# A change to a kernel

A Trainium2 kernel in raw Bass. Each change is traced through the code before it is run; then its result is given, and at the end why.

## The inputs

From the reference program:

~~~python
D_MODEL = 1024
BATCH = 1
SEQ = 128
DEPTH = 1
DEC_BATCH = 1
DEC_SEQ = 512
PAST_LEN = 128
GRID_W = 64
EPS = 1e-6
HY_CH = 512
HY_SHORT = 3
HY_EMB = 33
HY_FILT_HID = 64
HY_MIN_DECAY = math.log(1e-2) / 1.5
HY_MAX_DECAY = math.log(1e-2) / 0.3
GLA_HEADS = 4
GLA_DK = 64
GLA_DV = 128
GLA_KEY = GLA_HEADS * GLA_DK
GLA_VAL = GLA_HEADS * GLA_DV
GLA_RANK = 16
GLA_GATE_NORM = 16.0
GLA_CHUNK = 64
MIX_W = HY_CH + GLA_VAL
IN_COLS = 3 * HY_CH + 2 * GLA_KEY + 2 * GLA_VAL + 2 * GLA_RANK
PEER_HEADS = 8
PEER_NKEYS = 128
PEER_EXPERTS = PEER_NKEYS * PEER_NKEYS
PEER_DQ = 256
PEER_TOPK = 16
PEER_BLOCK = 128
kernel_name = "hyena_gla_peer_diffusion_step"
~~~

The reference program's inputs, by name, type and shape:

~~~text
x_prompt: float32 [1, 128, 1024]
x_sample: float32 [1, 512, 1024]
state_gla: float32 [1, 1, 2, 4, 64, 128]
c: float32 [1, 1024]
c_ctx: float32 [1024]
w_ada: float32 [1, 1024, 6144]
b_ada: float32 [1, 6144]
norm_pre1: float32 [1, 1024]
norm_post1: float32 [1, 1024]
norm_pre2: float32 [1, 1024]
norm_post2: float32 [1, 1024]
w_in: float32 [1, 1024, 3104]
hy_conv_w: float32 [1, 3, 1536]
hy_conv_b: float32 [1, 1536]
hf_w1: float32 [1, 33, 64]
hf_b1: float32 [1, 64]
hf_w2: float32 [1, 64, 64]
hf_b2: float32 [1, 64]
hf_w3: float32 [1, 64, 1024]
hf_freq: float32 [1, 64]
hy_bias: float32 [1, 512]
gla_w2_f: float32 [1, 16, 256]
gla_b_f: float32 [1, 256]
gla_w2_b: float32 [1, 16, 256]
gla_b_b: float32 [1, 256]
gla_norm: float32 [1, 128]
w_out: float32 [1, 1024, 1024]
peer_wq: float32 [1, 1024, 2048]
peer_keys: float32 [1, 8, 2, 128, 128]
peer_u: float32 [1, 16384, 1024]
peer_v: float32 [1, 16384, 1024]
~~~

## The kernel

This version passes the check below. Parts that the changes do not touch are left out, as marked.

~~~python
import math
from contextlib import ExitStack
import numpy as np
import concourse.bass as bass
from concourse import mybir
ALU = mybir.AluOpType
ACT = mybir.ActivationFunctionType
AX_X = mybir.AxisListType.X
F32 = mybir.dt.float32
F32R = mybir.dt.float32r
U32 = mybir.dt.uint32
U16 = mybir.dt.uint16
BF16 = mybir.dt.bfloat16
P = 128
# ... lines 15 to 32 left out
PH, NKEYS, TOPK = 8, 128, 16
HP = 2 * PH
HK = PH * TOPK
# ... lines 36 to 50 left out
TD = T - P
NTD = TD // P
TU = NT - 1
TA = TD - P
BLK_A = 52
# ... lines 56 to 58 left out
BLK_C = BLK_A + NTD * NB_B
# ... lines 60 to 66 left out
NDOT = 2 * HK
# ... lines 68 to 72 left out
TURN_BANK = (BLK_A + TURN_U + 2) % 4
def dots_before(n):
    m = n - BLK_A
    if m <= U_LAST:
        return -(-HK * m // (U_LAST + 1))
    if n <= BLK_C:
        return HK + DOTS_B * (m - U_LAST - 1)
# ... lines 80 to 87 left out
def values_before(n):
    return max(0, -(-HK * (n - V_FROM) // (NBLK - V_FROM)))
# ... lines 90 to 108 left out
def bass_hybrid_layer(nc, x, cvec, w_ada, w_in, w_out, w_q, cols, hfcols, hf_w1, hf_w2, hf_w3,
# ... lines 110 to 115 left out
    with ctx:
        base = 16 * KiB + 256
        def at(name, kib, shape, dt=F32):
            return nc.alloc_sbuf_tensor_at(name, shape, dt, offset=int(base + kib * KiB))
# ... lines 120 to 130 left out
        h2hi = at("h2hi", 60, [P, KD, T], F32R)
        wring = at("wring", 80, [P, 3, KD, 512])
        x0 = at("x0", 128, [P, CT, T])
        z = at("z", 138, [P, CT, T])
        x1 = at("x1", 148, [P, CT, T])
        zt = at("zt", 148, [P, NT, 512])
        kp = at("kp", 158, [P, NT, 512])
        km = at("km", 168, [P, NT, 512])
        Yc = at("Yc", 158, [P, NT, 512])
        Yn = at("Yn", 168, [P, NT, 512])
        Kcs = at("Kcs", 178, [P, NT, 2, 512])
        dec_sb = at("dec_sb", 178, [P, NT, 512])
        fh = at("fh", 188, [HID, 2, T])
        fw3 = at("fw3", 193, [HID, 2 * HY])
        Kscr = at("Kscr", 76, [P, D])
        ytmp = at("ytmp", 70, [P, 2, 512])
        qk = at("qk", 128, [P, 4, T])
        la = at("la", 138, [P, 4, T])
        bc = at("bc", 148, [P, 4, T])
        eq = at("eq", 158, [P, 4, T])
        ek = at("ek", 168, [P, 4, T])
        keT = at("keT", 178, [P, NT, 4, 128])
        am = at("am", 138, [P, 2, 2, 512])
        s_cur = at("s_cur", 188, [P, 2, 2, 128])
        spd = at("spd", 20, [P, 2, 4, 2, 2, 128])
        o_sb = at("o_sb", 148, [P, NT, 512])
        osq = at("osq", 146, [P, HEADS, DV])
        lr_sb = at("lr_sb", 178, [LRM, T])
        mix_sb = at("mix_sb", 148, [P, NT, D])
        diag = at("diag", 168, [P, 2, 512])
        sq_scr = at("sq_scr", 172, [P, D])
        h2T = at("h2T", 128, [P, KD, T])
        scores = at("scores", 148, [P, NT, HP, NKEYS])
        keysT = at("keysT", 188, [P, HP, NKEYS])
        qbuf = at("qbuf", 28, [P, 2, T])
        qwhi = at("qwhi", 128, [P, 2, KD, 128], F32R)
        qwlo = at("qwlo", 136, [P, 2, KD, 128], F32R)
# ... lines 168 to 174 stand in the diff
        ulo = at("ulo", 104, [P, 2, KD, 128], F32R)
        aout = at("aout", 112, [P, 4, TA])
        eA = at("eA", 122, [P, RING, 128])
        eB = at("eB", 126, [P, 2, TB, 128])
        gst = at("gst", 139, [P, 2, 128, 64])
        ugat = [at(f"ugat{b}", k, [P, D]) for b, k in enumerate((0, 4, 8, 12, 134))]
        junk = at("junk", 134, [P, D])
        h2row = [at("h2row_u", 36, [P, D]), at("h2row_p", 16, [P, D])]
        h2turn = at("h2turn", 144, [P, D])
        idxs = at("idxs", 118, [P, 2, HK], U32)
        dots = at("dots", 119, [P, 2, HK])
        gate_s = at("gate_s", 120, [P, 2, HK])
        vraw = [at(f"vraw{b}", k, [P, D]) for b, k in enumerate((122, 126, 130, 28))]
        ain = [at(f"ain{b}", k, [P, R2, TA]) for b, k in enumerate((139, 96))]
        gin = [at(f"gin{b}", k, [P, NHALF, R2, THALF]) for b, k in enumerate((147, 104))]
        whi = at("whi", 155, [P, R2, TD], F32R)
        wlo = at("wlo", 163, [P, R2, TD], F32R)
        vhi = at("vhi", 171, [P, R2, D], F32R)
        vlo = at("vlo", 187, [P, R2, D], F32R)
        vgat = at("vgat", 40, [P, VSLOT, D])
        y0 = at("y0", 56, [P, D])
        x1b = at("x1b", 60, [P, NT, D])
        yout = at("yout", 80, [P, NT, D])
        place = [203 * KiB]
        def small(name, shape, dt=F32):
            n = int(np.prod(shape[1:])) * 4
            t = nc.alloc_sbuf_tensor_at(name, shape, dt, offset=base + place[0])
            place[0] += (n + 31) // 32 * 32
            return t
        ident = small("ident", [P, 128])
        iota = small("iota", [P, 128])
        colv = small("colv", [P, C_ALL])
        mod = small("mod", [P, 6 * KD, 2])
        scale1 = small("scale1", [P, KD, 2])
        scale2 = small("scale2", [P, KD, 2])
        gcol = small("gcol", [P, 2, KD, 2])
        cs = small("cs", [P, KD, CG])
# ... lines 212 to 227 left out
        whi_qk = [at(f"whi_qk{c}", k, [P, KD, 128], F32R) for c, k in enumerate((36, 168, 172, 36))]
        whi_og = [at(f"whi_og{c}", k, [P, 2, 512], F32R) for c, k in enumerate((70, 180, 184, 36))]
# ... lines 230 to 244 left out
        selw = at("selw", 188, [P, NT, 3, HK])
        work = at("work", 140, [P, 10, HK])
# ... lines 247 to 283 left out
        unit = {u: n for n, u in enumerate(order)}
# ... lines 285 to 367 left out
        seq_dve = sem("seq_dve")
# ... lines 369 to 374 left out
        wslot = {l: n for n, l in enumerate(loads)}
# ... lines 376 to 433 left out
        topk_exp_in = sem("topk_exp_in")
# ... lines 435 to 460 left out
        assert BLK_A % 4 == 0 and BLK_C % 4 == 0 and BLK_C + 8 < NBLK and TURN_U + 1 == (NTD - 1) * NB_B - 1
# ... lines 462 to 469 left out
        def _(sp_):
# ... lines 471 to 503 left out
            small_load(gnrow[:], gnorm.rearrange("(o e) -> o e", o=1).broadcast_to([P, DV]), ld_lr)
            small_load(iota[:], iota_d, ld_lr)
# ... lines 506 to 542 left out
            loop(sp_, BLK_A // 4, step_a)
            HALF = NB_B // 2
            def store_g(c, half, part_):
                ii = slice(64 * part_, 64 * part_ + 64)
                sp_.dma_start(g_dram[bass.ds(c, 1)].rearrange("o p i t -> (o p) i t")[:, ii], gst[:, half, ii]
                              ).then_inc(g_stored[half], 16)
            def step_b(it, first):
                for b in range(NB_B):
                    n = it * NB_B + b + BLK_A
# ... lines 552 to 559 left out
                    elif b % HALF == HALF - 1:
                        half = b // HALF
                        sp_.wait_ge(gate_staged, it * 32 + 16 * (half + 1))
                        store_g(it * 2 + half, half, 0)
            loop(sp_, NTD, step_b)
            store_g(NTD * 2 - 1, 1, 1)
# ... lines 566 to 580 left out
            for n in range(BLK_C, NBLK):
# ... lines 582 to 590 left out
                if n == BLK_C + 6:
                    for b in range(2):
                        sp_.wait_ge(g_stored[b], 32 * NTD)
# ... lines 594 to 605 left out
            for n, t in enumerate([0] + list(range(1, NT))):
# ... lines 607 to 610 left out
        def _(pe):
            def rows(t):
                return slice(t * P, (t + 1) * P)
            def transposes(u, pieces):
                wait_bank_free(pe, u)
                for j, a in enumerate(pieces):
                    last = pe.transpose(bank(u, j * P, (j + 1) * P), a, ident[:])
                last.then_inc(bank_full, 1)
            def both(up, us, m, pieces, wait=None):
# ... lines 620 to 622 left out
                for j, (w, ap, as_) in enumerate(pieces):
# ... lines 624 to 656 left out
            for t in range(NT):
                for j, d in enumerate("fb"):
# ... lines 659 to 666 left out
            def spectrum(name, a_c, a_s, f0=0, f1=NT):
                for f in range(f0, f1):
                    for j, (d, a) in enumerate((("c", a_c), ("s", a_s))):
# ... lines 670 to 690 left out
            def by_column(name, m, hi, lo):
                for s in "ps":
                    wait_bank_free(pe, name + s)
                for k in range(KD):
                    for j, (w, h) in enumerate(((hi, hthi(k)), (hi, hTlo[:, k]), (lo, hthi(k)))):
# ... lines 696 to 767 left out
            def chunk_out(c):
# ... lines 769 to 773 left out
                for kt in range(2):
                    pair = bank(u, 256 * kt, 256 * kt + 256)
                    if c:
                        for j in range(2):
                            pe.matmul(pair, eq[:, 2 * j + kt, rows(c)], spd[:, j, c - 1, kt].rearrange("p x e -> p (x e)"),
# ... lines 779 to 845 left out
            def three_parts(ua, ub, whi_, wlo_):
                wait_bank_free(pe, ua)
                wait_bank_free(pe, ub)
                for k in range(KD):
                    for j, (w, h) in enumerate(((whi_, h2hi), (whi_, h2lo), (wlo_, h2hi))):
                        st, en = k == 0 and j == 0, k == KD - 1 and j == 2
                        first = pe.matmul(bank(ua, 0, TH), w[:, k, :], h[:, k, 0:TH], start=st, stop=en)
                        last = pe.matmul(bank(ub, 0, TH), w[:, k, :], h[:, k, TH:T], start=st, stop=en)
                first.then_inc(bank_full, 1)
                last.then_inc(bank_full, 1)
            pe.wait_ge(h2lo_ready, NT)
            for h in range(HP):
                pe.wait_ge(qwhi_ready, h + 1)
                pe.wait_ge(qwlo_ready, h + 1)
                three_parts(f"q{h}p", f"q{h}s", qwhi[:, h % 2], qwlo[:, h % 2])
                if h == 0:
                    for i in range(ADA_2, NADA):
                        ada_cols(i)
                else:
                    key_scores(h - 1)
                if h == 1:
                    gate_rows(1)
            key_scores(HP - 1)
            for b in range(8):
                pe.wait_ge(drained[b], len([u for u in order if unit[u] % 8 == b]))
            def first_products(n, b, first, beside=None):
                pe.wait_ge(uhi_ready, n + 1)
                pe.wait_ge(ulo_ready, n + 1)
                if not (first and b < 4):
                    pe.wait_ge(gelu_done, n - 3)
                for k in range(KD):
                    parts = ((uhi, h2hi), (uhi, h2lo), (ulo, h2hi))
                    for j, (w, h) in enumerate(parts):
                        last = pe.matmul(ps[:, b % 4, 0:TA], w[:, b % 2, k, :], h[:, k, LP:LP + TA],
                                         start=(k == 0 and j == 0), stop=(k == KD - 1 and j == 2))
                    if k == KD - 1:
                        last.then_inc(h_full, 1)
                    if beside:
                        beside(k)
            def step_a(it, first):
# ... lines 886 to 893 stand in the diff
                for j in range(3):
                    last = pe.transpose(ps[:, 6 + d % 2, j * P:(j + 1) * P], selw[:, 1 + d, j, :], ident[:])
# ... lines 896 to 902 stand in the diff
                        q = 4 * QB * b + k
                        tok = it * P + q
                        quad = q // 4
                        if q % 4 == 0 and not (first and quad < 4):
                            pe.wait_ge(gate_staged, it * 32 + quad - 3)
                        pe.wait_ge(onehot_ready, tok + 1)
                        if k == 0:
                            pe.wait_ge(onehot_j_ready, it * NB_B + b + 1)
                        o_ = ps[:, 4 + quad % 4, (q % 4) * P:(q % 4 + 1) * P]
                        pe.matmul(o_, eB[:, b % 2, k], eA[:, q % RING], start=True, stop=True).then_inc(onehot_used, 1)
                    if b == take_before:
                        pe.wait_ge(w_taken, 1)
                    first_products(it * NB_B + b + BLK_A, b, False, gate_matrix)
                    if b == turn_after:
                        pe.wait_ge(w0_ready, 1)
                        pe.wait_ge(gelu_done, BLK_A + TURN_U - 1)
                        pe.transpose(ps[:, TURN_BANK, 0:P], dots[:, 0, :], ident[:]).then_inc(w_turned, 1)
            loop(pe, NTD - 2, step_b)
            step_b(NTD - 2, False, TURN_U % NB_B)
            step_b(NTD - 1, False, take_before=(TURN_U + 2) % NB_B)
            for n in range(BLK_C, NBLK):
                first_products(n, n % 4, False)
            def second_ready(n):
                pe.wait_ge(vhi_ready, n + 1)
                pe.wait_ge(whi_ready, n + 1)
                pe.wait_ge(vlo_ready, n + 1)
                pe.wait_ge(wlo_ready, n + 1)
            def second_products(b, t, start, stop):
                for h in range(2):
                    for j, (w, v) in enumerate(((whi, vhi), (whi, vlo), (wlo, vhi))):
                        last = pe.matmul(ps[:, y_bank(t) + h, :], w[:, b, (t - 1) * P:t * P], v[:, b, h * 512:(h + 1) * 512],
                                         start=(start and j == 0), stop=(stop and j == 2))
                return last
            def step_2(it, first):
                for b in range(R2):
                    second_ready(it * R2 + b)
                    for t in range(1, NT):
                        if first and b == 0 and t == 1:
# ... lines 941 to 955 left out
        def _(dve):
            chain = [0]
            def seq(ins):
                chain[0] += 1
                ins.then_inc(seq_dve, 1)
                dve.wait_ge(seq_dve, chain[0])
            def rsqrt_mean(row, n, width, ms, rt, parts=1):
                v = stat[:, row, 0:n]
                if parts == 2:
                    seq(dve.tensor_tensor(v, v, stat[:, row, n:2 * n], ALU.add))
                dve.tensor_scalar(v, v, 1.0 / width, EPS, ALU.mult, ALU.add).then_inc(ms, 1)
# ... lines 967 to 971 left out
            dve.tensor_reduce(pick[:], ident[:].rearrange("p (g r) -> p r g", r=CG)[:, 0:2, :], AX_X, ALU.add
                              ).then_inc(const_ready, 1)
            dve.wait_ge(ld_filt, 16 * 5)
            for layer, (name, b) in enumerate((("fa", 0), ("fb", 1))):
                for s in "ps":
# ... lines 977 to 979 left out
                    dve.tensor_scalar(ft[:, 0, c0:c1], bank(u, 0, c1 - c0)[0:HID], hfc[:, b:b + 1], hfc[:, 2:3],
                                      ALU.add, ALU.mult).then_inc(drain_of(u), 1)
                for s in "ps":
                    wait_drained(dve, f"{name}_{s}")
                seq(dve.tensor_scalar(ft[:, 1], ft[:, 0], 1 / (2 * math.pi), MAGIC, ALU.mult, ALU.add))
                seq(dve.tensor_scalar(ft[:, 1], ft[:, 1], MAGIC, -2 * math.pi, ALU.subtract, ALU.mult))
                seq(dve.tensor_tensor(ft[:, 0], ft[:, 0], ft[:, 1], ALU.add))
                dve.tensor_scalar(ft[:, 0], ft[:, 0], PI, -PI, ALU.min, ALU.max).then_inc(f_arg, 1)
                dve.wait_ge(f_sin, layer + 1)
            def modulation(i):
# ... lines 990 to 992 left out
                dve.tensor_tensor(mod[:, 4 * i:4 * i + 4, :], seq_pair,
                                  colv[:, C_BADA + 4 * i:C_BADA + 4 * i + 4].unsqueeze(2).broadcast_to([P, 4, 2]),
                                  ALU.add).then_inc(drain_of(u), 1)
# ... lines 996 to 999 left out
            for t in range(NT):
                for j, d in enumerate("fb"):
# ... lines 1002 to 1007 left out
                dve.tensor_tensor(kp[:, t], ytmp[:, 0], ytmp[:, 1], ALU.add)
                dve.tensor_tensor(km[:, t], ytmp[:, 0], ytmp[:, 1], ALU.subtract).then_inc(kpm_ready, 1)
# ... lines 1010 to 1016 left out
            def modulated(dst, c, g):
                seq(dve.scalar_tensor_tensor(dst[:], mod[:, c:c + KD, :], 1.0,
                                             colv[:, g:g + KD].unsqueeze(2).broadcast_to([P, KD, 2]), ALU.add, ALU.mult))
            modulated(scale1, KD, C_PRE1)
            for h in range(2):
                u = f"tr1_p{h}"
                wait_unit(dve, u)
                for j in range(4):
                    k = 4 * h + j
                    last = dve.tensor_scalar(hT[:, k, 0:LP], bank(u, j * P, (j + 1) * P), scale1[:, k, 0:1],
                                             mod[:, k, 0:1], ALU.mult, ALU.add)
                last.then_inc(drain_of(u), 1)
            for k in range(KD):
                u = f"tr1_{k}"
                wait_unit(dve, u)
                dve.tensor_scalar(hT[:, k, LP:T], bank(u), scale1[:, k, 1:2], mod[:, k, 1:2],
                                  ALU.mult, ALU.add).then_inc(drain_of(u), 1)
            for k in range(KD):
                dve.wait_ge(hhi_ready, k + 1)
                dve.tensor_tensor(hTlo[:, k], hT[:, k], hthi(k).bitcast(F32), ALU.subtract).then_inc(hlo_ready, 1)
            def hy_low(g):
# ... lines 1038 to 1040 left out
                dve.tensor_tensor(hy_piece_of(wtile_lo(l), g), hy_piece_of(wtile(l), g), hy_piece_hi(g).bitcast(F32),
                                  ALU.subtract).then_inc(hylo_ready, 1)
            def qk_low(c):
# ... lines 1044 to 1046 left out
                dve.tensor_tensor(piece_chunk(wtile_lo(l), c), piece_chunk(wtile(l), c), whi_qk[c][:].bitcast(F32),
                                  ALU.subtract).then_inc(qklo_ready, 1)
            def og_low(p):
# ... lines 1050 to 1052 left out
                dve.tensor_tensor(piece_pair(wtile_lo(l), p), piece_pair(wtile(l), p), whi_og[p][:].bitcast(F32),
                                  ALU.subtract).then_inc(oglo_ready, 1)
# ... lines 1055 to 1057 left out
            for c in range(3 * CT):
                dst = (x0, x1, z)[c // CT]
                hy_low(c + HY_AHEAD)
                for s in "ps":
# ... lines 1062 to 1069 left out
                    for c0, c1, w in conv_rows(s):
                        d_, p_ = rows_of(c0, c1, w)
                        last = dve.scalar_tensor_tensor(d_[:, :, 1:w], p_[:, :, 0:w - 1], colv[:, cw:cw + 1],
                                                        d_[:, :, 1:w], ALU.mult, ALU.add)
                    seq(last)
                    cw = C_CW + 2 * 3 * CT + c
                    for c0, c1, w in conv_rows(s):
                        d_, p_ = rows_of(c0, c1, w)
                        last = dve.scalar_tensor_tensor(d_[:, :, 0:w - 1], p_[:, :, 1:w], colv[:, cw:cw + 1],
                                                        d_[:, :, 0:w - 1], ALU.mult, ALU.add)
# ... lines 1080 to 1087 left out
            dve.tensor_tensor(w_lr_lo[:], w_lr[:], w_lr_hi[:].bitcast(F32), ALU.subtract).then_inc(lrlo_ready, 1)
            for f in range(NT):
# ... lines 1090 to 1096 left out
                seq(dve.tensor_tensor(Yc[:, f], ytmp[:, 0], ytmp[:, 1], ALU.subtract))
# ... lines 1098 to 1101 left out
                dve.tensor_tensor(Yn[:, f], ytmp[:, 0], ytmp[:, 1], ALU.add).then_inc(y_ready, 1)
                dve.wait_ge(y_ready, f + 1)
            n = 0
            for c in range(CT):
                for s in "ps":
# ... lines 1107 to 1109 left out
                    dve.scalar_tensor_tensor(ytmp[:, n % 2, 0:c1 - c0], z[:, c, c0:c1], colv[:, C_HB + c:C_HB + c + 1],
                                             bank(u, 0, c1 - c0), ALU.mult, ALU.add).then_inc(drain_of(u), 1)
# ... lines 1112 to 1117 left out
            for j in range(4):
                for s in "ps":
# ... lines 1120 to 1123 left out
                    dve.tensor_scalar(eq[:, j, c0:c1], bank(u, 0, c1 - c0), b, None, ALU.add)
                    dve.tensor_scalar(la[:, j, c0:c1], bank(u, 0, c1 - c0), b, 0.0, ALU.add, ALU.min
# ... lines 1126 to 1128 left out
            dve.scalar_tensor_tensor(eq[:], la[:], -2.0, eq[:], ALU.mult, ALU.add).then_inc(ax_ready, 1)
# ... lines 1130 to 1133 left out
            seq(dve.tensor_tensor(la[:], la[:], eq[:], ALU.subtract))
            ones_b = ones_m[:, 0:P]
            for j in range(4):
                for c in range(NT):
# ... lines 1138 to 1140 left out
                    last = dve.tensor_tensor_scan(dst, ones_b, src, 0.0, ALU.mult, ALU.add)
# ... lines 1142 to 1148 left out
            for j in range(4):
                last = dve.tensor_tensor(bc4[:, j], bc4[:, j], hbend[:, j].unsqueeze(2).broadcast_to([P, NT, P]), ALU.subtract)
# ... lines 1151 to 1163 left out
            def er_of(r, j, c):
                return er[r, 2 * j:2 * j + 2, c].unsqueeze(2).broadcast_to([r.stop - r.start, 2, P])
# ... lines 1166 to 1171 left out
            for c, d in KV_ORDER:
# ... lines 1173 to 1177 left out
                for h in range(2):
                    r = slice(64 * h, 64 * h + 64)
                    kv = bank(u)[r].rearrange("p (k x e) -> p k x e", k=2, x=2)[:, :, h, :]
                    if c:
                        last = dve.tensor_tensor(s_cur[r, j], kv, spd[r, j, c - 1, :, h], ALU.add)
# ... lines 1183 to 1192 left out
            for c in range(NT):
                if c >= 2:
                    wait_unit(dve, f"o{c - 2}")
                for x in range(2):
                    u = f"at{c}{x}"
                    wait_unit(dve, u)
                    for j in range(2):
                        last = dve.tensor_tensor(am[:, c % 2, j].rearrange("p (k x t) -> p k x t", x=2, t=P)[:, :, x],
                                                 bank(u, 256 * j, 256 * j + 256).rearrange("p (k t) -> p k t", t=P),
                                                 mask[:, j].unsqueeze(1).broadcast_to([P, 2, P]), ALU.mult)
# ... lines 1203 to 1205 left out
                dve.tensor_tensor(am[:, c % 2, 0], am[:, c % 2, 0], am[:, c % 2, 1], ALU.add).then_inc(am_ready, 1)
# ... lines 1207 to 1210 left out
            def gate_diagonals(g):
                c, w = ((2 * KD, C_POST1), (5 * KD, C_POST2))[g]
                seq(dve.tensor_tensor(gcol[:, g], mod[:, c:c + KD, :],
                                      colv[:, w:w + KD].unsqueeze(2).broadcast_to([P, KD, 2]), ALU.mult))
                for n in range(4):
# ... lines 1216 to 1220 left out
                    dve.tensor_tensor(diag[:, n % 2].rearrange("p (k n) -> p k n", n=P),
                                      ident[:].unsqueeze(1).broadcast_to([P, 4, P]),
                                      gcol[:, g, 4 * h:4 * h + 4, s].unsqueeze(2).broadcast_to([P, 4, P]),
# ... lines 1224 to 1234 left out
            for c in range(NT):
                seq(dve.tensor_tensor(o_sb[:, c].rearrange("p (h e) -> p h e", e=DV), o_sb[:, c].rearrange("p (h e) -> p h e", e=DV),
                                      stat[:, 1, 4 * c:4 * c + 4].unsqueeze(2).broadcast_to([P, HEADS, DV]), ALU.mult))
# ... lines 1238 to 1240 left out
            def rsqrt_of(v, ms, rt, n):
                dve.tensor_scalar(v, v, 1.0 / D, EPS, ALU.mult, ALU.add).then_inc(ms, 1)
                dve.wait_ge(rt, n)
                seq(dve.reciprocal(v, v))
            def mixed(t):
                dve.wait_ge(mix_ssq, t + 1)
                v = stat[:, 2, t:t + 1]
                seq(dve.tensor_tensor(v, stat[:, 2, 8 + 2 * t:9 + 2 * t], stat[:, 2, 9 + 2 * t:10 + 2 * t], ALU.add))
                rsqrt_of(v, mix_ms, mix_rt, t + 1)
                seq(dve.scalar_tensor_tensor(mix_sb[:, t], mix_sb[:, t], v, g1row[:, seq_of(t)], ALU.mult, ALU.mult))
                dve.tensor_tensor(x_sb[:, t], x_sb[:, t], mix_sb[:, t], ALU.add).then_inc(x1_ready, 1)
# ... lines 1252 to 1255 left out
            def turned(t):
                s = seq_of(t)
                for h in range(2):
                    u = f"tr2_{t}{h}"
                    wait_unit(dve, u)
                    for j in range(4):
                        k = 4 * h + j
                        last = dve.tensor_scalar(h2T[:, k, t * P:(t + 1) * P], bank(u, j * P, (j + 1) * P), scale2[:, k, s:s + 1],
                                                 mod[:, 3 * KD + k, s:s + 1], ALU.mult, ALU.add)
# ... lines 1265 to 1270 left out
            dve.tensor_tensor(h2lo[:, :, TU * P:T], h2T[:, :, TU * P:T], h2hi[:, :, TU * P:T].bitcast(F32), ALU.subtract
# ... lines 1272 to 1274 left out
            dve.tensor_tensor(qwlo[:, 0], wtile(("q", 0))[:, :, 0:P], qwhi[:, 0].bitcast(F32), ALU.subtract).then_inc(qwlo_ready, 1)
# ... lines 1276 to 1282 left out
                seq(dve.match_replace(srep[:], v_[:, 0:8], s_, NEG))
                dve.max_index(i_[:, 0:8], v_[:, 0:8], s_)
                seq(dve.max(v_[:, 8:16], srep[:]))
                seq(dve.max_index(i_[:, 8:16], v_[:, 8:16], srep[:]))
            best = work[:, 0]
            pos = work[:, 1].bitcast(U32)
            def best_experts(t):
                val4 = sval[:, t].rearrange("p (h w) k -> p h w k", w=2)
                seq(dve.tensor_copy(itopf[:], sidx[:, t]))
                off = 0
                for a0, na, nb in CAND:
                    last = dve.tensor_tensor(cand[:, :, off:off + na * nb].rearrange("p h (a b) -> p h a b", b=nb),
                                             val4[:, :, 0, a0:a0 + na].unsqueeze(3).broadcast_to([P, PH, na, nb]),
                                             val4[:, :, 1, 0:nb].unsqueeze(2).broadcast_to([P, PH, na, nb]), ALU.add)
                    off += na * nb
                seq(last)
                for h in range(PH):
                    c_ = cand[:, h]
                    b0, b1 = best[:, 16 * h:16 * h + 8], best[:, 16 * h + 8:16 * h + 16]
                    seq(dve.max(b0, c_))
                    seq(dve.match_replace(crep[:], b0, c_, NEG))
                    dve.max_index(pos[:, 16 * h:16 * h + 8], b0, c_)
                    seq(dve.max(b1, crep[:]))
                    seq(dve.max_index(pos[:, 16 * h + 8:16 * h + 16], b1, crep[:]))
                bv = best.rearrange("p (h k) -> p h k", k=TOPK)
                seq(dve.tensor_tensor(selw[:, t, 2].rearrange("p (h k) -> p h k", k=TOPK), bv,
                                      bv[:, :, 0:1].broadcast_to([P, PH, TOPK]), ALU.subtract))
                sh = [work[:, 2 + j].bitcast(U32) for j in range(4)]
                ra, rb, tmp = work[:, 6], work[:, 7], work[:, 8]
                for j in range(4):
                    last = dve.tensor_scalar(sh[j], pos, 4 - j, None, ALU.logical_shift_right)
                seq(last)
                seq(dve.scalar_tensor_tensor(ra, sh[1], -2.0, sh[0], ALU.add, ALU.max))
                seq(dve.scalar_tensor_tensor(ra, sh[2], -8.0, ra, ALU.add, ALU.max))
                seq(dve.scalar_tensor_tensor(ra, sh[3], -24.0, ra, ALU.add, ALU.max))
                seq(dve.tensor_scalar(rb, ra, 8.0, 16.0, ALU.mult, ALU.add))
                seq(dve.scalar_tensor_tensor(rb, ra, 16.0, rb, ALU.mult, ALU.min))
# ... lines 1320 to 1333 stand in the diff
                up, us = f"sc{h}p", f"sc{h}s"
                wait_unit(dve, up)
                dve.tensor_copy(scores[:, 0, h], bank(up, 0, NKEYS)).then_inc(drain_of(up), 1)
                wait_unit(dve, us)
                dve.tensor_copy(scores[:, 1:NT, h], bank(us).rearrange("p (t n) -> p t n", n=NKEYS)).then_inc(drain_of(us), 1)
                wait_drained(dve, up)
                wait_drained(dve, us)
                for t in range(T_EARLY) if h else ():
                    best_keys(t, h - 1)
            for t in range(T_EARLY):
                best_keys(t, HP - 1)
            wait_gate_rows(1)
            for t in range(T_EARLY, NT):
                for h in range(HP):
                    best_keys(t, h)
            dve.wait_ge(h2row_ready, 1)
            for x, t in enumerate((TU, 0)):
                best_experts(t)
                seq(dve.scalar_tensor_tensor(work[:, 9], selw[:, t, 0], float(NKEYS), selw[:, t, 1], ALU.mult, ALU.add))
                dve.tensor_copy(idxs[:, x], work[:, 9]).then_inc(idx_ready, 1)
            for t in range(1, TU):
                best_experts(t)
            dve.sem_inc(topk_exp_in, 1)
            dve.wait_ge(topk_exp, 1)
            for t in range(NT):
                ev = selw[:, t, 2].rearrange("p (h k) -> p h k", k=TOPK)
                seq(dve.tensor_reduce(work[:, 2, 0:PH], ev, AX_X, ALU.add))
                seq(dve.reciprocal(work[:, 2, 0:PH], work[:, 2, 0:PH]))
                norm = work[:, 2, 0:PH].unsqueeze(2).broadcast_to([P, PH, TOPK])
                if t == 0:
                    seq(dve.tensor_tensor(gate_s[:, 1].rearrange("p (h k) -> p h k", k=TOPK), ev, norm, ALU.mult))
                elif t == TU:
                    dve.tensor_tensor(gate_s[:, 0].rearrange("p (h k) -> p h k", k=TOPK), ev, norm, ALU.mult).then_inc(sel_ready, 1)
                    dve.wait_ge(sel_ready, t)
                else:
                    dve.tensor_tensor(ev, ev, norm, ALU.mult).then_inc(sel_ready, 1)
                    dve.wait_ge(sel_ready, t)
            for d in range(NTD):
# ... lines 1372 to 1377 left out
            dve.wait_ge(ulo_ready, BLK_A + 1)
            def split_u(n, b):
                dve.wait_ge(uhi_ready, n + 1)
                dve.wait_ge(h_full, n - 1)
                dve.tensor_tensor(ulo[:, b % 2], uraw[:, b % 4], uhi[:, b % 2].bitcast(F32), ALU.subtract).then_inc(ulo_ready, 1)
            def dot(g):
                x, k = g // HK, g % HK
# ... lines 1385 to 1387 left out
                dve.tensor_tensor_reduce(ugat[g % GSLOT][:], ugat[g % GSLOT][:], h2row[x][:], 1.0, 0.0, ALU.mult, ALU.add,
# ... lines 1389 to 1392 left out
            for n in range(BLK_A, BLK_C):
                m = n - BLK_A
# ... lines 1395 to 1398 left out
                for k in range(TB):
# ... lines 1400 to 1402 left out
                    dve.tensor_scalar(eA[:, q % RING], iota[:], cols_hk[:, 0, q:q + 1], cols_hk[:, 2, q:q + 1],
                                      ALU.is_equal, ALU.mult).then_inc(onehot_ready, 1)
                    if k == 3:
                        split_u(n + 1, n + 1)
# ... lines 1407 to 1411 left out
            for n in range(BLK_C, NBLK):
                if n + 1 < NBLK:
                    split_u(n + 1, n + 1)
# ... lines 1415 to 1423 left out
            def low_parts(n):
                s = n % R2
                dve.wait_ge(vhi_ready, n + 1)
                dve.tensor_tensor(vlo[:, s], vraw[s][:], vhi[:, s].bitcast(F32), ALU.subtract).then_inc(vlo_ready, 1)
                dve.wait_ge(whi_ready, n + 1)
                dve.tensor_tensor(wlo[:, s].rearrange("p (c t) -> p c t", t=THALF), gin[n // R2 % 2][:, :, s],
                                  whi[:, s].bitcast(F32).rearrange("p (c t) -> p c t", t=THALF), ALU.subtract).then_inc(wlo_ready, 1)
            def add_value(g):
# ... lines 1432 to 1436 left out
                else:
                    dve.wait_ge(v_added, g)
                    dve.scalar_tensor_tensor(y0[:], vgat[:, s], dots[:, 1, g:g + 1], y0[:], ALU.mult, ALU.add
# ... lines 1440 to 1451 left out
            def finish(n, t):
# ... lines 1453 to 1457 left out
                dve.tensor_tensor(yout[:, t], yout[:, t], x1b[:, t], ALU.add).then_inc(y_fin, 1)
# ... lines 1459 to 1462 left out
        def _(act):
            chain = [0]
            def seq(ins):
                chain[0] += 1
                ins.then_inc(seq_act, 1)
                act.wait_ge(seq_act, chain[0])
# ... lines 1469 to 1511 left out
            def spectrum_out(f):
                for j, d in enumerate("cs"):
# ... lines 1514 to 1637 left out
            for h in range(HP):
# ... lines 1639 to 1642 left out
                for a, s in enumerate("ps"):
# ... lines 1644 to 1650 left out
            def split_u(n, b, first):
                act.wait_ge(u_landed[b % 4], n_round(n, b))
                if not (first and b < 2):
                    act.wait_ge(h_full, n - 1)
                    act.wait_ge(ulo_ready, n - 1)
                act.activation(uhi[:, b % 2], uraw[:, b % 4], ACT.Copy).then_inc(uhi_ready, 1)
            def n_round(n, b):
                return (n - b % 4) * 4 + 16
            def gelu(n, b, first):
                act.wait_ge(h_full, n + 1)
                if not first:
                    act.wait_ge(a_stored[b % 4], (n - b % 4) * 4)
                act.activation(aout[:, b % 4], ps[:, b % 4, 0:TA], ACT.Gelu_apprx_tanh).then_inc(gelu_done, 1)
            split_u(0, 0, True)
            def pair(n, b, first, first_split):
                split_u(n + 1, b + 1, first_split)
                gelu(n, b, first)
            def stage(it, b, first):
                for quad in range(QB * b, QB * b + QB):
                    act.wait_ge(onehot_used, it * P + 4 * (quad + 1))
                    half, off = quad // 16, (quad % 16) * 4
                    if quad % 16 == 0 and not first:
                        act.wait_ge(g_stored[half], it * 32)
                    act.activation(gst[:, half, :, off:off + 4], ps[:, 4 + quad % 4, :].rearrange("p (q i) -> p i q", q=4),
                                   ACT.Copy).then_inc(gate_staged, 1)
            def slot_keys(m):
                act.wait_ge(cl_drained, m // NB_B + 1)
                if m >= 2:
                    act.wait_ge(onehot_used, TB * (m - 1))
                for k in range(TB):
                    q = TB * m + k
                    last = act.activation(eB[:, m % 2, k], iota[:], ACT.Abs, bias=cols_hk[:, 1, q:q + 1], scale=-1.0)
                seq(last)
                act.activation(eB[:, m % 2], eB[:, m % 2], ACT.Relu, bias=1.0, scale=-1.0).then_inc(onehot_j_ready, 1)
            def slot_gelu(x):
                act.wait_ge(dot_done, HK * (x + 1))
                act.activation(dots[:, x], dots[:, x], ACT.Gelu_apprx_tanh).then_inc(dots_gelu, 1)
            for b in range(4):
                pair(b, b, True, b == 0)
            with act.Fori(1, BLK_A // 4 - 1) as it:
# ... lines 1691 to 1702 stand in the diff
                    split_u(n + 1, b + 1, False)
                    if n == BLK_A + GELU_U:
                        slot_gelu(0)
                    if n + 1 < BLK_C:
                        slot_keys(n + 1 - BLK_A)
                    stage(it, b, first)
                    gelu(n, b, False)
            for it in range(NTD):
                step_b(it, it == 0)
            def high_v(n):
                s = n % R2
                if n >= R2:
                    act.wait_ge(s2_used, n - R2 + 1)
                act.wait_ge(v_landed[s], 16 * (n // R2 + 1))
                act.activation(vhi[:, s], vraw[s][:], ACT.Copy).then_inc(vhi_ready, 1)
            def high_w(n):
                act.wait_ge(w_ready, n + 1)
                act.activation(whi[:, n % R2].rearrange("p (c t) -> p c t", t=THALF), gin[n // R2 % 2][:, :, n % R2], ACT.Copy
                               ).then_inc(whi_ready, 1)
            for n in range(BLK_C, NBLK):
                if n + 1 < NBLK:
                    split_u(n + 1, (n + 1) % 4, False)
                if n == NBLK - 1:
                    for b in range(R2):
                        high_v(b)
                gelu(n, n % 4, False)
            for n in range(NBLK):
                if n >= R2:
                    high_v(n)
                high_w(n)
                if n == GELU_P:
                    slot_gelu(1)
            for t in range(NT):
                if t == 0:
                    act.wait_ge(v_added, HK)
                else:
                    act.wait_ge(y_tile, t)
# ... lines 1740 to 1744 left out
        def _(pool):
# ... lines 1746 to 1749 left out
            for t in range(NT):
                wait_drained(pool, f"og{t}")
                o_ = og_sb[:, t].rearrange("p (h e) -> p h e", e=DV)
                pool.tensor_tensor(o_, o_, gnrow[:].unsqueeze(1).broadcast_to([P, HEADS, DV]), ALU.mult).then_inc(gate_ready, 1)
            for t in range(NT - 1):
                tt = slice(t * P, (t + 1) * P)
                pool.wait_ge(h2hi_ready, t + 1)
                pool.tensor_tensor(h2lo[:, :, tt], h2T[:, :, tt], h2hi[:, :, tt].bitcast(F32), ALU.subtract).then_inc(h2lo_ready, 1)
            pool.wait_ge(h2lo_ready, NT)
            for h in range(1, HP):
                l = ("q", 512 * (h // 4))
                pool.wait_ge(qwhi_ready, h + 1)
                pool.wait_ge(qwlo_ready, h)
                if h % 4 == 0 or h == 1:
                    wait_w(pool, l)
                pool.tensor_tensor(qwlo[:, h % 2], wtile(l)[:, :, (h % 4) * P:(h % 4 + 1) * P], qwhi[:, h % 2].bitcast(F32),
                                   ALU.subtract).then_inc(qwlo_ready, 1)
            def split_u(n, b, first):
                pool.wait_ge(uhi_ready, n + 1)
                if not (first and b < 2):
                    pool.wait_ge(h_full, n - 1)
                pool.tensor_tensor(ulo[:, b % 2], uraw[:, b % 4], uhi[:, b % 2].bitcast(F32), ALU.subtract).then_inc(ulo_ready, 1)
            def step_u(it, first):
                for b in range(4):
                    split_u(it * 4 + b, b, first)
            def gather_u(g):
                if g >= GSLOT:
                    pool.wait_ge(dot_done, g - GSLOT + 1)
                pool.indirect_dma_start(out=ugat[g % GSLOT][:], out_offset=None, in_=u_rows,
                                        in_offset=bass.IndirectOffsetOnAxis(ap=idxs[:, g // HK, g % HK:g % HK + 1], axis=0)
                                        ).then_inc(u_gathered[g % GSLOT], 16)
            def gather_v(k):
                if k >= VSLOT:
                    pool.wait_ge(v_added, k - VSLOT + 1)
                pool.indirect_dma_start(out=vgat[:, k % VSLOT], out_offset=None, in_=v_tab,
                                        in_offset=bass.IndirectOffsetOnAxis(ap=idxs[:, 1, k:k + 1], axis=0)
                                        ).then_inc(v_gathered[k % VSLOT], 16)
            step_u(0, True)
            with pool.Fori(1, POOL_FROM // 4) as it:
                step_u(it, False)
            pool.wait_ge(x1_stored, 16)
            pool.wait_ge(idx_ready, 1)
            for b in range(4):
                split_u(POOL_FROM + b, b, False)
                gather_u(b)
            with pool.Fori(POOL_FROM // 4 + 1, BLK_A // 4) as it:
                step_u(it, False)
            split_u(BLK_A, 0, False)
            pool.wait_ge(idx_ready, 2)
            for g in range(4, NDOT):
                gather_u(g)
            pool.wait_ge(h_full, NBLK)
            for k in range(HK):
                gather_v(k)
def shape_constants():
    f32 = np.float32
    dec, feat = [], []
    deltas = np.abs(np.linspace(math.log(1e-2) / 1.5, math.log(1e-2) / 0.3, HY, dtype=f32))
    for L in (LP, LS):
        t = np.linspace(0.0, 1.0, L, dtype=f32)[:, None]
        dec.append(np.exp(-t * deltas[None, :]).astype(f32))
        bands = (EMB - 1) // 2
        w = (f32(2.0 * math.pi) * np.arange(L, dtype=f32)[:, None] / f32(L)).astype(f32)
        f = np.linspace(1e-4, bands - 1, bands, dtype=f32)[None, :]
        a = (f * w).astype(f32)
        feat.append(np.concatenate([t, np.cos(a), -np.sin(a)], axis=-1).astype(f32).T)
    decay = np.concatenate(dec).reshape(NT, P, HY).transpose(1, 0, 2)
    def tables(L):
        ang = np.pi * np.outer(np.arange(L), 2 * np.arange(L) + 1) / (2 * L)
        return np.cos(ang), np.sin(ang)
    C, S = tables(LS)
    fwd = np.stack([C, S], 1).reshape(4, P, 2, LS).transpose(1, 0, 2, 3)
    inv = np.stack([C.T / LS, S.T / LS], 1).reshape(4, P, 2, LS).transpose(1, 0, 2, 3)
    C, S = tables(LP)
    tabp = np.stack([C, S, C.T / LP, S.T / LP], 1)
    s = np.arange(P)
    masks = np.stack([s[:, None] <= s[None, :], s[:, None] >= s[None, :]], 1)
    c = {"zfeat": np.concatenate(feat, 1), "decay": decay, "tab_fwd": fwd, "tab_inv": inv, "tab_p": tabp,
         "masks": masks, "ident": np.eye(P), "iota": np.broadcast_to(np.arange(P), (P, P))}
    return {k: np.ascontiguousarray(v, dtype=f32) for k, v in c.items()}
def kernel(**inputs):
    import concourse.bacc as _bacc
    from concourse.bass_utils import run_bass_kernel_spmd as _run
    a = {k: np.asarray(v) for k, v in inputs.items()}
    def columns(v):
        return v.reshape(-1, P).T
    cols = [columns(a["b_ada"][0]), columns(a["norm_pre1"][0]), columns(a["norm_pre2"][0]),
            columns(a["norm_post1"][0]), columns(a["norm_post2"][0]),
            columns(a["hy_conv_w"][0].reshape(-1)), columns(a["hy_conv_b"][0]), columns(a["hy_bias"][0]),
# ... lines 1839 to 1869 left out
~~~

## The check

Each version is built for the chip and then run in the instruction-level simulator with its race detector on. The run must end, and the outputs must be finite and agree with the reference within bounds. A version can fail by a data race, a semaphore race, a deadlock, NaN or inf, wrong values, a read of memory that it has not written, or a refusal by the build. The simulator fills memory that was never written with NaN and refuses most reads of bytes that still belong to an earlier tile. The race detector takes semaphore waits and drains, with what follows from them, as order. Queue order serves between TensorE's matmuls and transposes, except in the row-tile case below; on another engine it does not order a compute instruction's write after an earlier compute instruction's read, whatever the distance. It also counts as data races, when nothing orders them, two engines on one PSUM bank and 32-partition quadrant, reads included; two matmuls from different row tiles of one tiling mode into one bank and quadrant; and two Pool instructions in which different Q7 cores both read or both write the same 16 partitions, the cores being counted from each operand's start partition. A wait on an engine's compute instruction covers its earlier compute instructions. Most reads of SBUF or PSUM bytes last written under another tensor's name are refused, padding included.

## Change 1, to the kernel above

~~~diff
--- before.py
+++ after.py
@@ -168,7 +168,7 @@
         srep = at("srep", 201, [P, NKEYS])
         crep = at("crep", 128, [P, NCAND])
         cand = at("cand", 129, [P, PH, NCAND])
-        oneh = at("oneh", 132, [P, HK, 16])
+        tree = at("tree", 132, [P, HK, 8])
         cols_hk = at("cols_hk", 28, [P, 3, TD])
         uraw = at("uraw", 80, [P, 4, KD, 128])
         uhi = at("uhi", 96, [P, 2, KD, 128], F32R)
@@ -886,8 +886,6 @@
                 for b in range(4):
                     first_products(it * 4 + b, b, first)
             def slots_to_rows(d):
-                if d >= NTD:
-                    return
                 pe.wait_ge(sel_ready, d + 1)
                 if d >= 2:
                     pe.wait_ge(cl_drained, d - 1)
@@ -896,7 +894,9 @@
                 last.then_inc(cl_full, 1)
             loop(pe, BLK_A // 4 - 1, step_a)
             for n in range(BLK_A - 4, BLK_A):
-                first_products(n, n % 4, False, slots_to_rows if n == BLK_A - 1 else None)
+                first_products(n, n % 4, False)
+            for d in range(NTD):
+                slots_to_rows(d)
             def step_b(it, first, turn_after=None, take_before=None):
                 for b in range(NB_B):
                     def gate_matrix(k):
@@ -1320,14 +1320,27 @@
                 for m, c in ((4.0, 32.0), (2.0, 48.0)):
                     seq(dve.tensor_scalar(tmp, ra, m, c, ALU.mult, ALU.add))
                     seq(dve.tensor_tensor(rb, rb, tmp, ALU.min))
-                seq(dve.tensor_tensor(rb, pos, rb, ALU.subtract))
+                ra_u, rb_u = work[:, 6].bitcast(U32), work[:, 7].bitcast(U32)
+                seq(dve.tensor_tensor(tmp, pos, rb, ALU.subtract))
+                dve.tensor_copy(ra_u, ra)
+                seq(dve.tensor_copy(rb_u, tmp))
                 i4 = itopf[:].rearrange("p (h w) k -> p h w k", w=2)
-                for j, rank in enumerate((ra, rb)):
-                    seq(dve.tensor_tensor(oneh[:], rank.unsqueeze(2).broadcast_to([P, HK, 16]),
-                                          iota[:, 0:16].unsqueeze(1).broadcast_to([P, HK, 16]), ALU.is_equal))
-                    o4 = oneh[:].rearrange("p (h k) a -> p h k a", k=TOPK)
-                    seq(dve.tensor_tensor(o4, o4, i4[:, :, j, :].unsqueeze(2).broadcast_to([P, PH, TOPK, 16]), ALU.mult))
-                    seq(dve.tensor_reduce(selw[:, t, j], oneh[:], AX_X, ALU.add))
+                for j, rank in enumerate((ra_u, rb_u)):
+                    bit = [work[:, 2 + i].bitcast(U32) for i in range(4)]
+                    for i in range(4):
+                        last = dve.tensor_scalar(bit[i], rank, 1 << i, None, ALU.bitwise_and)
+                    def half(lo):
+                        return i4[:, :, j, lo:lo + 8].unsqueeze(2).broadcast_to([P, PH, TOPK, 8])
+                    seq(last)
+                    t4 = tree[:].rearrange("p (h k) a -> p h k a", k=TOPK)
+                    seq(dve.tensor_copy(t4, half(0)))
+                    seq(dve.copy_predicated(t4, bit[3].rearrange("p (h k) -> p h k", k=TOPK).unsqueeze(3)
+                                            .broadcast_to([P, PH, TOPK, 8]), half(8)))
+                    for i in (2, 1, 0):
+                        w = 1 << i
+                        seq(dve.copy_predicated(tree[:, :, 0:w], bit[i].unsqueeze(2).broadcast_to([P, HK, w]),
+                                                tree[:, :, w:2 * w]))
+                    seq(dve.tensor_copy(selw[:, t, j], tree[:, :, 0]))
             dve.wait_ge(h2lo_ready, NT)
             dve.wait_ge(stored, 16)
             for h in range(HP):
@@ -1691,12 +1704,12 @@
                 for b in range(4):
                     pair(it * 4 + b, b, False, False)
             for n in range(BLK_A - 4, BLK_A):
-                if n == BLK_A - 2:
+                split_u(n + 1, (n + 1) % 4, False)
+                if n == BLK_A - 1:
                     act.wait_ge(topk_exp_in, 1)
                     act.activation(selw[:, :, 2], selw[:, :, 2], ACT.Exp).then_inc(topk_exp, 1)
-                if n == BLK_A - 1:
                     slot_keys(0)
-                pair(n, n % 4, False, False)
+                gelu(n, n % 4, False)
             def step_b(it, first):
                 for b in range(NB_B):
                     n = it * NB_B + b + BLK_A
~~~

### Trace

1. Hunks in order:
 - Layout: `oneh` [P, HK, 16] at 132 KiB (8 KiB, 132 to 140) becomes `tree` [P, HK, 8] at 132 (4 KiB, 132 to 136).
 - PE: the `if d >= NTD: return` guard goes from `slots_to_rows`.
 - PE: `slots_to_rows` no longer runs beside `first_products(BLK_A-1)` but in a loop of NTD trips after it. Banks 6 and 7; `sel_ready`, `cl_drained`, `cl_full`.
 - DVE: one-hot selection becomes a bit tree with `copy_predicated`, using `work` rows 2 to 8, `tree` and `selw[:, t, j]`.
 - ACT: for the last four blocks `pair` is opened into `split_u(n+1)` and `gelu(n)`. The exp (`topk_exp_in`, `topk_exp`) moves from n = BLK_A-2 to BLK_A-1, after `split_u(BLK_A)`; `slot_keys(0)` sits between that split and the gelu.

2. Constants: T = 640, TD = 512, NTD = 4, NT = 5, TU = 4, HK = 128, KD = 8, BLK_A = 52. The old callback ran for k = 0..7, so its guard stopped d = 4..7; the new loop is 0..3, and the guard is not needed.

3. PE order: can the move deadlock? `first_products(51)` needs `uhi_ready` 52 (ACT's `split_u(51)`, made at n = 50), `ulo_ready` 52 (Pool) and `gelu_done` 48 (gelus 0..47). The gelus up to 50 precede the exp on ACT's queue.
 ACT at n = 51 first does `split_u(52)`: `h_full` 51 and `ulo_ready` 51, both met without block 51's products. It then waits for `topk_exp_in`, which DVE raises after `best_experts`. DVE goes on to `sel_ready`, PE transposes, and `cl_drained` comes from the DVE loop whose body (1372 to 1377) is left out. ACT's `slot_keys(0)` then passes, and gelu(51) needs `h_full` 52, already raised. No cycle appears in the printed lines.

4. PSUM: `slots_to_rows` uses banks 6 and 7, products use 0 to 3. The gate matrices use banks 4 to 7, but each waits `onehot_ready`, which DVE increments only in its later block loop, after its loop over d. The bank reuse closes there.

5. Tree arithmetic: `ra` is cast in place to `ra_u` over equal bytes, and `tmp` to `rb_u`; the `seq` on the second copy covers the first, an earlier instruction of the same engine. Rank r in 0..15: `bit[3]` picks index 8..15 over 0..7, then w = 4, 2, 1 fold the upper half on bits 2, 1, 0. For r = 13 (1101): the half 8..15, then 12..15 by bit 2, then 12..13 because bit 1 is clear, then 13. That equals the one-hot pick.
 Each fold reads `w:2*w` and writes `0:w`, which are disjoint. The masks take rows 2 to 5, ranks rows 6 and 7; nothing collides.

6. Operands: masks and data are SBUF, on VectorE, all starting at partition 0, with at most three free dims ([8, 16, 8]). No quadrant difference arises. The masks are U32, nonzero where the bit is set. The Trainium skill does not say which mask dtypes `copy_predicated` accepts; nothing printed rules this one out.

7. Who else owns 132 to 136 KiB? Candidates are `eB` (126 onward), `ugat[4]` at 134 ([P, D], 4 KiB, so 134 to 138), and `vraw` at 130 later. `tree` overlaps `ugat[4]` in 134 to 136, that is, rows 64..127 of HK. The old `oneh` overlapped it as well, so some order had to separate Pool's gather into it from DVE's last `best_experts`.

8. `eB` first: `slot_keys(0)` waits `cl_drained` 1, after every `best_experts`. That one is held.

9. Now `ugat[4]`. Its slot count line is not printed, but five buffers are built and indexed by `g % GSLOT`; with five slots, g = 4 is the first use of the one at 134 and takes no `dot_done` wait (`if g >= GSLOT`). Pool's lines before it are `split_u(BLK_A, 0, False)`, `pool.wait_ge(idx_ready, 2)`, then `for g in range(4, NDOT): gather_u(g)`.
 `idx_ready` 2 comes after `best_experts(TU)` and `best_experts(0)` only. DVE then runs `for t in range(1, TU): best_experts(t)`: three more tokens tiles, t = 1, 2, 3, all through `tree`.
 So the other wait must cover them: Pool's `split_u(52)` waits `uhi_ready` 53.

10. Who raises `uhi_ready` to 53? ACT's `split_u(52)`. Before: exp with `wait_ge(topk_exp_in, 1)` at n = 50, `slot_keys(0)` with `cl_drained` 1 at n = 51, and only then `pair(51)`, whose first part is `split_u(52)`. Both waits stand after all five `best_experts` on DVE, so the gather was ordered behind them.
 After: at n = 51 `split_u(n + 1, ...)` is issued first, and only then `act.wait_ge(topk_exp_in, 1)`. The split needs `u_landed`, `h_full` 51 and `ulo_ready` 51.

11. Does any of those three carry DVE's t = 1..3? `ulo_ready` 51 is Pool's own splits, the latest wait on DVE on the way being `idx_ready` 1. `h_full` 51 is PE's block 50, needing `uhi_ready`, `ulo_ready` and `gelu_done` 47; PE meets `sel_ready` only after block 51. `u_landed` comes from SP, whose block loads are partly left out, but their natural tie is to buffer reuse, not to DVE's selection. `h_full` 51 in Pool's own wait adds nothing. No printed path remains.

12. Hence Pool's gather 4 writes 134 to 138 by DMA with nothing ordering it against DVE's writes and reads of `tree` at 134 to 136 for t = 1, 2, 3. Under a happens-before detector the timing hardly matters. If the DMA lands inside a selection, `tree` would also be read under another tensor's name, and ranks would be wrong; those are consequences of the same missing order. Gathers 0 to 3 go to 0 to 16 KiB, and g = 5 waits `dot_done` 1.

13. Remaining ACT places: exp reads `selw[:, :, 2]` after `topk_exp_in`, and DVE resumes on `topk_exp`. `split_u(52)` overwrites `uhi[:, 0]` after block 50's `h_full` 51 and `ulo_ready` 51. Both close.

14. Weighing: the deadlock, bank and arithmetic questions closed. The displaced wait leaves the gather into `ugat[4]` unordered with `tree`, and this holds on every schedule as a missing edge. The read under another name needs particular timing, so it ranks second. The forecast is a data race in SBUF between Pool's gather and DVE's selection.

Verdict before the run: it fails with a data race (chance of passing: 6 in 100).

### Result

The version failed with a data race.

~~~text
RaceCondition: Single-core race (core 0)
WRITE(ugat4_111) without proper synchronization with prior op READ(tree_98) which is DVE instruction #1287, but this WRITE is only synchronized with DVE instructions through #1044. The current op is SDMA packets on SWDGE queue 0 (qPoolDynamic) engines 0,1,2,3,4,5,6,7,8,9,10,11,12,13,14,15 (#4 on engine 0).
Prior Instruction I-10683 : DVE CopyPredicated wait:S[seq_dve]>=716 out=[dt.float32@tree_98_set:[[1024, 128], [8, 128], [1, 4]]] in=[dt.uint32@work_182_set+512:[[1280, 128], [1, 128], [0, 4]], dt.float32@tree_98_set+4:[[1024, 128], [8, 128], [1, 4]]]  update:S[seq_dve]++1
Current Instruction I-16997 :  PL DMACopy out=[dt.float32@ugat4_111_set:[[1024, 128], [1, 1024]]] in=[dt.float32@in_u_rows_set:[[1024, 16384], [1, 1024]], dt.uint32@idxs_116_set+4:[[256, 128], [1, 1]], R[Pool_last_index_16995]] queue=qPoolDynamic mode=Copy oob_is_err=True cce_op=AluOpType.bypass single_packet=False ant_dge_precooked=False  update:S[u_gathered4]+=16
~~~

## Trying a fix

Steps 9 to 12 found it. `ugat4_111` is gather 4; `tree_98` is read by DVE #1287, the w = 1 fold. Pool's order reaches only #1044, through `idx_ready` 2. Pool needs `topk_exp_in` before gather 4; waiting there keeps ACT's early `split_u(52)`.

~~~diff
--- before.py
+++ after.py
@@ -1810,4 +1810,5 @@
             split_u(BLK_A, 0, False)
             pool.wait_ge(idx_ready, 2)
+            pool.wait_ge(topk_exp_in, 1)
             for g in range(4, NDOT):
                 gather_u(g)
~~~

DVE raises `topk_exp_in` after the last `best_experts`, whose closing `seq` has already waited, so gather 4 follows every access to `tree`. Pool issues `split_u(BLK_A)` before the new wait, and no printed DVE line up to `topk_exp_in` needs gather 4, so no cycle appears. The remaining risk is another order that the later `uhi_ready` 53 used to carry through left-out lines, or a fault the race hid; both look small. Chance of passing: 88 in 100.

The patched version passed the check.

The patched version passed, so gather 4 needed this order; the run was not on a chip. The patch cures the fault; gather 4 gives up starting during t = 1, 2, 3. Putting the exp ahead of `split_u(52)` would undo part of the change. The cause's "the w = 1 fold" is false: `tree_98_set+4` with `[1, 4]`, and `work_182_set+512` (row 4, `bit[2]`), give w = 4. No run tested another hunk alone.

## Why change 1 failed

The deciding rule is the checker's: semaphore waits or drains, with what follows from them, must order the two accesses. In the passing kernel ACT waited for `topk_exp_in` at n = 50, ahead of `pair(51)`, so Pool's wait on `uhi_ready` 53 carried all five selections. The Trainium skill's architecture page calls unsynchronised concurrent access a real hazard, so a chip can have its selection or gathered row corrupted when the two overlap; how often is not run.

The trace in hindsight. Steps 9 to 11 decided it and hold: `idx_ready` 2 stops short of t = 1, 2, 3, and `split_u(52)` no longer follows `topk_exp_in`. The pair in the message is the one forecast. Step 7's list of owners is incomplete: `h2T` (128 to 148), `qwhi` (128 to 136) and `junk` (134 to 138), among others, also lie over parts of 132 to 136; none of them is in the reported pair.

Step 9 took `GSLOT` as five from the five buffers; the message's `ugat4` with `idxs` at +4 fits. Step 8 rested on `cl_drained`, whose increment is in left-out lines, though ACT's printed wait on `topk_exp_in` ahead of `slot_keys(0)` gives the same order. Step 11 rested on SP loads partly left out; the message's limit of #1044 settles that no other path orders the gather. The read of `tree` bytes under the gather's name, which step 12 held possible, was not reported by the failing run; the patched version rules it out, since its gather waits for all selections. Step 12's "ranks would be wrong" is false: the ranks lie in `work` rows 6 and 7, and `tree` holds the key indices from `itopf`, so the values copied to `selw[:, t, j]` would be wrong.

To carry over. When a producer step is moved ahead of a wait, list what other engines learned through that step's semaphore, especially the first use of a buffer overlaid on scratch memory, which has no reuse wait of its own.
